# Moving the identity matrix and the layer-norm statistics out of permanent SBUF into the feed-forward scratch, and doubling the DMA scratch

A Trainium2 kernel in raw Bass, reviewed for correctness before it was run.

## The reference

~~~python
import jax
import jax.numpy as jnp
from jax import lax
import numpy as np
D_MODEL = 2048
BATCH = 1
SEQ = 512
DEPTH = 1
D_MIX = D_MODEL
W_POOL = D_MIX // 4
W_CONV = D_MIX // 4
W_DSA = D_MIX // 4
W_NSA = D_MIX - W_POOL - W_CONV - W_DSA
HEAD_DIM = 128
POOL_WINDOWS = (2, 4, 8, 16)
N_POOL_GROUPS = len(POOL_WINDOWS)
POOL_GROUP = W_POOL // N_POOL_GROUPS
CONV_WIDTH = 31
DSA_HEADS = W_DSA // HEAD_DIM
IDX_HEADS = 8
IDX_DIM = 64
DSA_TOPK_MAX = 256
NSA_HEADS = W_NSA // HEAD_DIM
NSA_CMP_BLOCK = 32
NSA_CMP_STRIDE = 16
NSA_SEL_BLOCK = 64
NSA_SEL_TOPK = 16
NSA_WINDOW = 512
Q_BLOCK = 128
D_FF = ((8 * D_MODEL + 3 * 256 - 1) // (3 * 256)) * 256
DN_ALPHA = (2 * DEPTH) ** 0.25
DN_BETA = (8 * DEPTH) ** -0.25
ATTN_SCALE = HEAD_DIM ** -0.5
IDX_SCALE = (IDX_HEADS * IDX_DIM) ** -0.5
IN_SIZES = (
    W_POOL,
    W_CONV, W_CONV,
    W_DSA, HEAD_DIM, HEAD_DIM,
    IDX_HEADS * IDX_DIM, IDX_DIM, IDX_HEADS,
    W_NSA,
    HEAD_DIM, HEAD_DIM,
    HEAD_DIM, HEAD_DIM,
    HEAD_DIM, HEAD_DIM,
    NSA_HEADS * 3,
)
IN_OFFSETS = tuple(int(v) for v in np.cumsum(IN_SIZES)[:-1])
D_IN = int(sum(IN_SIZES))
kernel_name = 'hybrid_pool_conv_dsa_nsa_deepnorm'
def _alibi_slopes():
    n = DSA_HEADS + NSA_HEADS
    s = np.power(2.0, -8.0 * np.arange(1, n + 1) / n).astype(np.float32)
    return jnp.asarray(s[0::2]), jnp.asarray(s[1::2])
def _layernorm(x, g, b, eps=1e-5):
    xf = x.astype(jnp.float32)
    mu = jnp.mean(xf, axis=-1, keepdims=True)
    var = jnp.mean(jnp.square(xf - mu), axis=-1, keepdims=True)
    y = (xf - mu) * lax.rsqrt(var + eps) * g.astype(jnp.float32) + b.astype(jnp.float32)
    return y.astype(x.dtype)
def _masked_softmax(s, mask):
    s = jnp.where(mask, s, -jnp.inf)
    m = jnp.max(s, axis=-1, keepdims=True)
    m = jnp.where(jnp.isfinite(m), m, 0.0)
    e = jnp.where(mask, jnp.exp(s - m), 0.0)
    return e / jnp.maximum(jnp.sum(e, axis=-1, keepdims=True), 1e-30)
def _sweep_blocks(fn, n_tokens):
    n_blocks = n_tokens // Q_BLOCK
    out = lax.map(fn, jnp.arange(n_blocks) * Q_BLOCK)
    out = jnp.moveaxis(out, 0, 1)
    return out.reshape((out.shape[0], n_blocks * Q_BLOCK) + out.shape[3:])
def _pool_mixer(u, w, scale):
    B, S, _ = u.shape
    ug = u.astype(jnp.float32).reshape(B, S, N_POOL_GROUPS, POOL_GROUP)
    cs = jnp.cumsum(ug, axis=1)
    pos = jnp.arange(S)
    outs = []
    for gi, win in enumerate(POOL_WINDOWS):
        c = cs[:, :, gi]
        prev = jnp.pad(c, ((0, 0), (win, 0), (0, 0)))[:, :S]
        cnt = jnp.minimum(pos + 1, win).astype(jnp.float32)[None, :, None]
        outs.append((c - prev) / cnt - ug[:, :, gi])
    d = jnp.stack(outs, axis=2)
    y = jnp.einsum('bsgc,gcd->bsgd', d, w.astype(jnp.float32)).reshape(B, S, W_POOL)
    return (y * scale.astype(jnp.float32)).astype(u.dtype)
def _conv_module(a, gate, conv_w, conv_b, ln_g, ln_b, pw_w, pw_b):
    h = a * jax.nn.sigmoid(gate)
    hp = jnp.pad(h, ((0, 0), (CONV_WIDTH - 1, 0), (0, 0)))
    h = lax.conv_general_dilated(hp, conv_w[:, None, :], window_strides=(1,), padding='VALID',
                                 dimension_numbers=('NWC', 'WIO', 'NWC'),
                                 feature_group_count=W_CONV) + conv_b
    h = jax.nn.silu(_layernorm(h, ln_g, ln_b))
    return h @ pw_w + pw_b
def _dsa_attention(q, k, v, iq, ik, iw, slopes):
    B, S, _ = q.shape
    q = q.reshape(B, S, DSA_HEADS, HEAD_DIM)
    iq = iq.reshape(B, S, IDX_HEADS, IDX_DIM)
    iw = iw.astype(jnp.float32) * IDX_SCALE
    topk = min(DSA_TOPK_MAX, S // 4)
    s_pos = jnp.arange(S)
    b_ix = jnp.arange(B)[:, None, None]
    def block(t0):
        t_pos = t0 + jnp.arange(Q_BLOCK)
        qb = lax.dynamic_slice_in_dim(q, t0, Q_BLOCK, axis=1)
        iqb = lax.dynamic_slice_in_dim(iq, t0, Q_BLOCK, axis=1)
        iwb = lax.dynamic_slice_in_dim(iw, t0, Q_BLOCK, axis=1)
        logits = jnp.einsum('bthd,bsd->bths', iqb, ik).astype(jnp.float32)
        score = jnp.einsum('bths,bth->bts', jax.nn.relu(logits), iwb)
        score = jnp.where(s_pos[None, None, :] <= t_pos[None, :, None], score, -jnp.inf)
        _, idx = lax.top_k(score, topk)
        kg = k[b_ix, idx]
        vg = v[b_ix, idx]
        dist = (t_pos[None, :, None] - idx).astype(jnp.float32)
        a = jnp.einsum('bthd,btjd->bhtj', qb, kg).astype(jnp.float32) * ATTN_SCALE
        a = a - slopes[None, :, None, None] * dist[:, None]
        p = _masked_softmax(a, (dist >= 0)[:, None])
        return jnp.einsum('bhtj,btjd->bthd', p.astype(vg.dtype), vg)
    return _sweep_blocks(block, S).reshape(B, S, W_DSA)
def _compress_blocks(raw, blk_idx, pos, w1, w2):
    B = raw.shape[0]
    blocks = raw[:, blk_idx] + pos
    h = jax.nn.gelu(blocks.reshape(B, blk_idx.shape[0], -1) @ w1)
    return h @ w2
def _nsa_attention(q, ck, cv, sk, sv, wk, wv, g, pos_k, pos_v, k_w1, k_w2, v_w1, v_w2, slopes):
    B, S, _ = q.shape
    q = q.reshape(B, S, NSA_HEADS, HEAD_DIM)
    t_all = jnp.arange(S)
    n_cmp = (S - NSA_CMP_BLOCK) // NSA_CMP_STRIDE + 1
    starts = np.arange(n_cmp) * NSA_CMP_STRIDE
    blk_idx = starts[:, None] + np.arange(NSA_CMP_BLOCK)[None, :]
    ends = blk_idx[:, -1]
    k_cmp = _compress_blocks(ck, blk_idx, pos_k, k_w1, k_w2)
    v_cmp = _compress_blocks(cv, blk_idx, pos_v, v_w1, v_w2)
    cd = (t_all[:, None] - ends[None, :]).astype(jnp.float32)
    a = jnp.einsum('bthd,bcd->bhtc', q, k_cmp).astype(jnp.float32) * ATTN_SCALE
    a = a - slopes[:, None, None] * cd
    p_cmp = _masked_softmax(a, cd >= 0)
    o_cmp = jnp.einsum('bhtc,bcd->bthd', p_cmp.astype(v_cmp.dtype), v_cmp)
    n_sel = S // NSA_SEL_BLOCK
    sel_start = np.arange(n_sel) * NSA_SEL_BLOCK
    overlap = ((starts[:, None] < sel_start[None, :] + NSA_SEL_BLOCK)
               & (ends[:, None] >= sel_start[None, :])).astype(np.float32)
    imp = jnp.einsum('bhtc,cn->btn', p_cmp, overlap)
    t_blk = t_all // NSA_SEL_BLOCK
    j = jnp.arange(n_sel)
    forced = (j[None, :] == 0) | (j[None, :] == t_blk[:, None]) | (j[None, :] == t_blk[:, None] - 1)
    imp = jnp.where(forced[None], jnp.inf, imp)
    imp = jnp.where((j[None, :] <= t_blk[:, None])[None], imp, -jnp.inf)
    n_top = min(NSA_SEL_TOPK, n_sel)
    _, sel_idx = lax.top_k(imp, n_top)
    ks_b = sk.reshape(B, n_sel, NSA_SEL_BLOCK, HEAD_DIM)
    vs_b = sv.reshape(B, n_sel, NSA_SEL_BLOCK, HEAD_DIM)
    wk_p = jnp.pad(wk, ((0, 0), (NSA_WINDOW, 0), (0, 0)))
    wv_p = jnp.pad(wv, ((0, 0), (NSA_WINDOW, 0), (0, 0)))
    b_ix = jnp.arange(B)[:, None, None]
    in_blk = jnp.arange(NSA_SEL_BLOCK)
    win_off = jnp.arange(Q_BLOCK + NSA_WINDOW) - NSA_WINDOW
    def block(t0):
        t_pos = t0 + jnp.arange(Q_BLOCK)
        qb = lax.dynamic_slice_in_dim(q, t0, Q_BLOCK, axis=1)
        idx = lax.dynamic_slice_in_dim(sel_idx, t0, Q_BLOCK, axis=1)
        kg = ks_b[b_ix, idx].reshape(B, Q_BLOCK, n_top * NSA_SEL_BLOCK, HEAD_DIM)
        vg = vs_b[b_ix, idx].reshape(B, Q_BLOCK, n_top * NSA_SEL_BLOCK, HEAD_DIM)
        kpos = (idx[..., None] * NSA_SEL_BLOCK + in_blk).reshape(B, Q_BLOCK, -1)
        sd = (t_pos[None, :, None] - kpos).astype(jnp.float32)
        a = jnp.einsum('bthd,btjd->bhtj', qb, kg).astype(jnp.float32) * ATTN_SCALE
        a = a - slopes[None, :, None, None] * sd[:, None]
        o_slc = jnp.einsum('bhtj,btjd->bthd', _masked_softmax(a, (sd >= 0)[:, None]).astype(vg.dtype), vg)
        kw_b = lax.dynamic_slice_in_dim(wk_p, t0, Q_BLOCK + NSA_WINDOW, axis=1)
        vw_b = lax.dynamic_slice_in_dim(wv_p, t0, Q_BLOCK + NSA_WINDOW, axis=1)
        wpos = t0 + win_off
        wd = (t_pos[:, None] - wpos[None, :]).astype(jnp.float32)
        wmask = (wd >= 0) & (wd < NSA_WINDOW) & (wpos[None, :] >= 0)
        a = jnp.einsum('bthd,bkd->bhtk', qb, kw_b).astype(jnp.float32) * ATTN_SCALE
        a = a - slopes[:, None, None] * wd
        o_win = jnp.einsum('bhtk,bkd->bthd', _masked_softmax(a, wmask).astype(vw_b.dtype), vw_b)
        return jnp.stack([o_slc, o_win], axis=2)
    o_sw = _sweep_blocks(block, S)
    gates = jax.nn.sigmoid(g.reshape(B, S, NSA_HEADS, 3))
    o = gates[..., 0:1] * o_cmp + gates[..., 1:2] * o_sw[:, :, 0] + gates[..., 2:3] * o_sw[:, :, 1]
    return o.reshape(B, S, W_NSA)
def setup_inputs(seed: int = 0) -> dict:
    key = jax.random.key(seed)
    ks = jax.random.split(key, 24)
    L = DEPTH
    def nrm(k, shape, scale):
        return jax.random.normal(k, shape, jnp.float32) * scale
    return {
        'x': nrm(ks[0], (BATCH, SEQ, D_MODEL), 1.0),
        'w_in': nrm(ks[1], (L, D_MODEL, D_IN), D_MODEL ** -0.5),
        'w_out': nrm(ks[2], (L, D_MIX, D_MODEL), D_MIX ** -0.5 * DN_BETA),
        'pool_w': nrm(ks[3], (L, N_POOL_GROUPS, POOL_GROUP, POOL_GROUP), POOL_GROUP ** -0.5),
        'pool_scale': 1.0 + nrm(ks[4], (L, W_POOL), 0.1),
        'conv_w': nrm(ks[5], (L, CONV_WIDTH, W_CONV), CONV_WIDTH ** -0.5),
        'conv_b': nrm(ks[6], (L, W_CONV), 0.02),
        'conv_ln_g': 1.0 + nrm(ks[7], (L, W_CONV), 0.05),
        'conv_ln_b': nrm(ks[8], (L, W_CONV), 0.02),
        'conv_pw_w': nrm(ks[9], (L, W_CONV, W_CONV), W_CONV ** -0.5),
        'conv_pw_b': nrm(ks[10], (L, W_CONV), 0.02),
        'cmp_pos_k': nrm(ks[11], (L, NSA_CMP_BLOCK, HEAD_DIM), 0.1),
        'cmp_pos_v': nrm(ks[12], (L, NSA_CMP_BLOCK, HEAD_DIM), 0.1),
        'cmp_k_w1': nrm(ks[13], (L, NSA_CMP_BLOCK * HEAD_DIM, HEAD_DIM), (NSA_CMP_BLOCK * HEAD_DIM) ** -0.5),
        'cmp_k_w2': nrm(ks[14], (L, HEAD_DIM, HEAD_DIM), HEAD_DIM ** -0.5),
        'cmp_v_w1': nrm(ks[15], (L, NSA_CMP_BLOCK * HEAD_DIM, HEAD_DIM), (NSA_CMP_BLOCK * HEAD_DIM) ** -0.5),
        'cmp_v_w2': nrm(ks[16], (L, HEAD_DIM, HEAD_DIM), HEAD_DIM ** -0.5),
        'ln1_g': 1.0 + nrm(ks[17], (L, D_MODEL), 0.05),
        'ln1_b': nrm(ks[18], (L, D_MODEL), 0.02),
        'ln2_g': 1.0 + nrm(ks[19], (L, D_MODEL), 0.05),
        'ln2_b': nrm(ks[20], (L, D_MODEL), 0.02),
        'w_gate_up': nrm(ks[21], (L, D_MODEL, 2 * D_FF), D_MODEL ** -0.5),
        'w_down': nrm(ks[22], (L, D_FF, D_MODEL), D_FF ** -0.5 * DN_BETA),
    }
def reference(x, w_in, w_out, pool_w, pool_scale, conv_w, conv_b, conv_ln_g, conv_ln_b,
              conv_pw_w, conv_pw_b, cmp_pos_k, cmp_pos_v, cmp_k_w1, cmp_k_w2, cmp_v_w1, cmp_v_w2,
              ln1_g, ln1_b, ln2_g, ln2_b, w_gate_up, w_down):
    slopes_dsa, slopes_nsa = _alibi_slopes()
    for l in range(DEPTH):
        (u_pool, c_a, c_g, d_q, d_k, d_v, i_q, i_k, i_w,
         n_q, n_ck, n_cv, n_sk, n_sv, n_wk, n_wv, n_g) = jnp.split(x @ w_in[l], IN_OFFSETS, axis=-1)
        y_pool = _pool_mixer(u_pool, pool_w[l], pool_scale[l])
        y_conv = _conv_module(c_a, c_g, conv_w[l], conv_b[l], conv_ln_g[l], conv_ln_b[l],
                              conv_pw_w[l], conv_pw_b[l])
        y_dsa = _dsa_attention(d_q, d_k, d_v, i_q, i_k, i_w, slopes_dsa)
        y_nsa = _nsa_attention(n_q, n_ck, n_cv, n_sk, n_sv, n_wk, n_wv, n_g,
                               cmp_pos_k[l], cmp_pos_v[l], cmp_k_w1[l], cmp_k_w2[l],
                               cmp_v_w1[l], cmp_v_w2[l], slopes_nsa)
        mix = jnp.concatenate([y_pool, y_conv, y_dsa, y_nsa], axis=-1)
        x = _layernorm(DN_ALPHA * x + mix @ w_out[l], ln1_g[l], ln1_b[l])
        gate, up = jnp.split(x @ w_gate_up[l], 2, axis=-1)
        x = _layernorm(DN_ALPHA * x + (jax.nn.silu(gate) * up) @ w_down[l], ln2_g[l], ln2_b[l])
    return x
_drawn_inputs = setup_inputs
def setup_inputs(seed=0):
    import zlib
    import numpy as np
    out = dict(_drawn_inputs(seed))
    spreads = {}
    factors = {'conv_b': 8.0,
     'conv_ln_g': 6.256,
     'conv_ln_b': 24.303,
     'conv_pw_b': 8.0,
     'cmp_pos_k': 8.0,
     'cmp_pos_v': 7.445,
     'cmp_k_w1': 4.116,
     'cmp_k_w2': 4.119,
     'ln1_b': 2.731,
     'ln2_b': 2.875,
     'pool_scale': 3.813}
    for name, (base, spread) in spreads.items():
        noise = np.random.default_rng([zlib.crc32(name.encode()), seed]).standard_normal(out[name].shape)
        drawn = base * np.exp(spread * noise) if base else spread * noise
        out[name] = jnp.asarray(drawn.astype(out[name].dtype))
    for name, factor in factors.items():
        out[name] = (out[name] * factor).astype(out[name].dtype)
    return out
~~~

## The kernel before

This version passed the check below.

Parts that the change does not touch are left out, as marked.

~~~python
from collections import namedtuple
from contextlib import ExitStack
import numpy as np
import concourse.bass as bass
from concourse import mybir
F32 = mybir.dt.float32
F32R = mybir.dt.float32r
ALU = mybir.AluOpType
ACT = mybir.ActivationFunctionType
AX = mybir.AxisListType
P = 128
SEQ = 512
D_MODEL = 2048
KT = D_MODEL // P
TT = SEQ // P
D_FF = 5632
HEADS = 4
IDX_HEADS, IDX_DIM = 8, 64
TOPK = min(256, SEQ // 4)
CONV_WIDTH = 31
CMP_BLOCK, CMP_STRIDE = 32, 16
N_CMP = (SEQ - CMP_BLOCK) // CMP_STRIDE + 1
N_COL = N_CMP + 1
COL_TILES = P // N_COL
ALPHA = 2.0 ** 0.25
LN_EPS = 1e-5
ATTN_SCALE = float(P) ** -0.5
IDX_SCALE = float(IDX_HEADS * IDX_DIM) ** -0.5
SLOPES_DSA = [2.0 ** -(2 * h + 1) for h in range(HEADS)]
SLOPES_NSA = [2.0 ** -(2 * h + 2) for h in range(HEADS)]
MASKED = -1e30
PICKED = -3e38
SLAB = 2048
C_POOL, C_A, C_G, C_DQ, C_IQ, C_IK, C_NQ, C_NG = 0, 512, 1024, 1536, 2304, 2816, 2888, 4168
W_IKW, W_NG = IDX_DIM + IDX_HEADS, 3 * HEADS
W_PARTS = ((0, 0, 4), (1, 0, 4), (0, 4, 8), (1, 4, 8), (0, 8, KT), (1, 8, KT))
X_PARTS = ((0, 2), (2, 4), (4, 8), (8, 12), (12, KT))
FIRST_LOADS = (("w", 0), ("x", 0), ("w", 1), ("x", 1), ("w", 2), ("w", 3), ("x", 2), ("w", 4), ("w", 5), ("x", 3), ("x", 4))
N_IDX, N_IKWG, N_CONV, N_POOL, N_QKV = 0, 4, 5, 13, 17
N_IN = 33
N_OUT = 16
FF_CHUNKS = D_FF // P
FF_GROUPS = FF_CHUNKS // 4
S_IQ, S_IKWG, S_CONV, S_SPARE, S_POOL, S_DQ, S_DK, S_DV, S_NQ = 0, 4, 5, 9, 10, 14, 18, 19, 20
S_CK, S_CV, S_SK, S_SV, S_WK, S_WV = 24, 25, 26, 27, 28, 29
N_SLOTS = 30
CONV_OUT = [S_SPARE, S_CONV, S_CONV + 1, S_CONV + 2]
CONV_BANKS = [2, 3, 4, 5]
VEC_ROWS = CONV_WIDTH + 5
V_CB, V_LG, V_LB, V_PB, V_PS = range(CONV_WIDTH, VEC_ROWS)
UNITS = [(S_DQ + h, S_DK, S_DV, SLOPES_DSA[h]) for h in range(HEADS)]
for _h in range(HEADS):
    UNITS += [(S_NQ + _h, S_SK, S_SV, SLOPES_NSA[_h]), (S_NQ + _h, S_WK, S_WV, SLOPES_NSA[_h])]
N_UNITS = len(UNITS)
N_TILES = N_UNITS * TT
SLAB_OF = {S_POOL + g: N_POOL + g for g in range(4)}
SLAB_OF.update({S_DQ + s: N_QKV + s for s in range(16)})
T_SLOTS = [S_IQ, S_IQ + 1, S_IQ + 2, S_IQ + 3, S_IKWG, S_CONV + 3, S_CONV, S_CONV + 1]
RING = len(T_SLOTS)
EARLY = 6
TURN_LAG = EARLY
WEIGH_LAG = TURN_LAG + 2
OUT_LAG = WEIGH_LAG + 1
LO_LAG = OUT_LAG + 1
X1_BANKS = [0, 1, 2, 3, 4, 5, 0, 1, 2, 3, 6, 7, 0, 1, 2, 3]
PE_BLOCKS = 2
SEL_OFF = [None, 0, 2 * P, 5 * P]
MIX_ORDER = [0, 1, 4, 5, 6, 7, 2, 3] + list(range(8, 16))
MIX_BANKS = [4, 5, 6, 7, 4, 5, 6, 7]
GRAN = SLAB // 2
SHIFT = 8
HALF_TOKS = SEQ // 2
S_ORDER = ("s1", "s2", "s4", "s3")
TAIL_SLOTS = ((0, 32), (2, 32), (4, 63), (5, 63), (1, 32), (3, 32), (0, 33), (2, 33))
PIECES = 7
LOWS = 12
Unit = namedtuple("Unit", "u q par m k")
def ff_units():
    kinds = []
    for g in range(FF_GROUPS - 1):
        kinds += [(4 * g, None), (4 * g + 1, None), (4 * g + 2, None), (None, 2 * g), (None, 2 * g + 1), (4 * g + 3, None)]
    kinds += [(FF_CHUNKS - 4, None), (FF_CHUNKS - 3, None)]
    return [Unit(u, PIECES * u, u % 2, m, k) for u, (m, k) in enumerate(kinds)]
FF_UNITS = ff_units()
TAIL_Q = PIECES * len(FF_UNITS)
N_DOWN = 2 * (FF_GROUPS - 1)
# ... lines 87 to 94 left out
def build(nc, x, x_t, w_in, w_out, pool_w, pool_scale, conv_w, conv_b, conv_ln_g, conv_ln_b, conv_pw_w,
          conv_pw_b, cmp_pos_k, cmp_pos_v, cmp_k_w1, cmp_k_w2, cmp_v_w1, cmp_v_w2, ln1_g, ln1_b,
          ln2_g, ln2_b, w_gate_up, w_down, out):
    with ExitStack() as ctx:
        def sb(name, shape, dt=F32, where=ctx):
            return where.enter_context(nc.sbuf_tensor(name, shape, dt))
        def sem(name):
            return ctx.enter_context(nc.semaphore(name))
        psum = ctx.enter_context(nc.psum_tensor("psum", [P, 8, SEQ], F32))
        eps = sb("eps", [P, 1])
        std = sb("std", [P, TT])
        w_room = sb("w_room", [P, 4 * SLAB + P + SHIFT], F32R)
        w_hi, w_lo = (w_room[:, SHIFT + at:SHIFT + at + 2 * SLAB].rearrange("p (s n) -> p s n", s=2)
                      for at in (0, 2 * SLAB + P))
        act = sb("act", [P, 2, KT, SEQ], F32R)
        act_hi, act_lo = act[:, 0, :, :], act[:, 1, :, :]
        raw = sb("raw", [P, 2, SLAB])
        stats = sb("stats", [P, TT, 4, 6])
        moments = sb("moments", [P, TT, 2])
        rstd = sb("rstd", [P, TT])
        shift = sb("shift", [P, TT])
        ident = sb("ident", [P, P])
        mixing = ExitStack()
        with mixing:
            def sbm(name, shape):
                return sb(name, shape, F32, mixing)
            proj = sbm("proj", [P, N_SLOTS, SEQ])
            dist = sbm("dist", [P, SEQ])
            sel = sbm("sel", [P, 9 * P])
            pt = sbm("pt", [P, 2, 13 * P])
            blk = sbm("blk", [P, 2, CMP_BLOCK * CMP_BLOCK])
            cmp_p = sbm("cmp_p", [P, 16 * N_COL])
            vecs = sbm("vecs", [P, 4, VEC_ROWS])
            pos = sbm("pos", [P, 2 * CMP_BLOCK])
            iwg = sbm("iwg", [P, TT, W_IKW + W_NG])
            cmp_dist = sbm("cmp_dist", [P, TT * N_COL])
            cmp_kT = sbm("cmp_kT", [P, N_COL])
            cmp_h = sbm("cmp_h", [P, 2, N_COL])
            cmp_v = sbm("cmp_v", [P, P])
            ident_sum = sbm("ident_sum", [P, N_COL])
            w2 = sbm("w2", [P, 2, P])
            inv_count = sbm("inv_count", [P, 16])
            top8 = sbm("top8", [P, 8])
            row_max = sbm("row_max", [P, RING])
            neg_max = sbm("neg_max", [P, RING])
            row_sum = sbm("row_sum", [P, RING])
            row_inv = sbm("row_inv", [P, RING])
            cmp_m = sbm("cmp_m", [P, 16])
            cmp_r = sbm("cmp_r", [P, 16])
            v1_room = sbm("v1_room", [P, SLAB])
        feed = ExitStack()
        feed_ctx = ctx.enter_context(feed)
        acc_scope = ExitStack()
        with acc_scope:
            acc = sb("acc", [P, TT, D_MODEL], F32, acc_scope)
        nat = sb("nat", [P, 2, SEQ], F32, feed)
        hs4 = sb("hs4", [P, 2, 2, HALF_TOKS], F32R, feed)
        hs21 = sb("hs21", [P, 2, 2, SEQ], F32R, feed)
        stage = sb("stage", [P, 4, 2, SEQ], F32, feed)
        raw_c = sb("raw_c", [P, 2, GRAN], F32, feed)
        temps = sb("temps", [P, 5, HALF_TOKS], F32, feed)
        a12_scope = ExitStack()
        with a12_scope:
# ... lines 158 to 216 left out
        hs2, hs1 = hs21[:, :, :, 0:HALF_TOKS], hs21[:, :, :, HALF_TOKS:SEQ]
        def h_tile(k, part, i):
            room = ((h11, h12), (hs3, h22))[i // 2][k // 2]
            return room[:, part, k % 2, (i % 2) * P:(i % 2 + 1) * P]
        kh = KT // 2
        s_hi = {"s1": xs_1[:, 1, :, :], "s2": xs_2[:, 0, :, :], "s4": xs_4[:, 0, :, :],
                "s3": act_hi[:, 0:kh, HALF_TOKS:SEQ]}
        s_lo_part = {"s1": xs_1[:, 0, :, :], "s2": xs_2[:, 1, :, :], "s4": xs_4[:, 1, :, :],
                     "s3": act_lo[:, 0:kh, HALF_TOKS:SEQ]}
        s_source = {"s1": s1, "s2": a22, "s4": a12, "s3": a11}
        g2_temp, s_temp, p5_temp, p16_temp, p167_temp = (temps[:, i, :] for i in range(5))
        rstd_diagonal, ones_row = temps[:, 0, 0:P], temps[0:1, 0, P:2 * P]
        silu_g = temps[:, 3:5, :].rearrange("p a n -> p (a n)")
        r1 = [psum[:, 4 + i, 0:HALF_TOKS] for i in range(2)]
        r2, r3 = psum[:, 6, 0:HALF_TOKS], psum[:, 7, 0:HALF_TOKS]
        d1, d2, d3 = psum[:, 2:4, :], psum[:, 0:2, :], psum[:, 5:8:2, :]
        pt_flat = pt[:, :, :].rearrange("p a b -> p (a b)")
        aux_weights = {"v0": proj[:, S_IQ:S_IQ + 4, :].rearrange("p k s -> p (k s)"), "v1": v1_room[:, :],
                       "pool": pt_flat[:, 0:SEQ], "pw": pt_flat[:, SEQ:SEQ + SLAB]}
        raw_loaded = [sem(f"raw_loaded{i}") for i in range(2)]
        aux_loaded = {name: sem(f"aux_loaded_{name}") for name in aux_weights}
        aux_used = sem("aux_used")
        split_begun = sem("split_begun")
        hi_done = sem("hi_done")
        split_done = sem("split_done")
        slab_done = sem("slab_done")
        x_loaded = [sem(f"x_loaded{i}") for i in range(len(X_PARTS))]
        small_loaded = sem("small_loaded")
        const_ready = sem("const_ready")
        ident_ready = sem("ident_ready")
        xt_hi = sem("xt_hi")
        xt_lo = sem("xt_lo")
# ... lines 249 to 368 left out
        N_AUX = 2
# ... lines 370 to 380 left out
        def _(sp):
# ... lines 382 to 444 left out
            sp.wait_ge(mix_split, 16)
            nc.sync.dma_start(acc[:, :, :], x_dram).then_inc(resid_loaded, 16)
            nc.sync.dma_start(ln1_gain[:, :], ln1_g.to_broadcast([P, D_MODEL])).then_inc(ln_loaded, 16)
            nc.sync.dma_start(ln1_bias[:, :], ln1_b.to_broadcast([P, D_MODEL])).then_inc(ln_loaded, 16)
# ... lines 449 to 466 left out
            def load_block(un, slot, k_half, col_half):
                if un.k is None:
                    at = (un.m + 2) * P + col_half * D_FF
                    block_load(slot, k_half, slice(at, at + P))
# ... lines 471 to 524 left out
            def store(i, done, ready, blocks):
                sp.wait_ge(done, ready)
                cols = slice(blocks[0] * SEQ, (blocks[-1] + 1) * SEQ)
                nc.sync.dma_start(out_dram[:, i, cols], acc[:, i, cols]).then_inc(stored, 16)
            stores = [(i, y_ready[i], 1, (0, 1, 2, 3)) for i in range(TT - 1)]
            for n in range(PE_BLOCKS):
                stores.append((TT - 1, y_copied, n + 1, (n,)))
                stores.append((TT - 1, y_ready[TT - 1], n + 1, (PE_BLOCKS + n,)))
            for i, done, ready, blocks in stores:
                store(i, done, ready, blocks)
            sp.wait_ge(stored, 16 * len(stores))
        @block.gpsimd
        def _(pool):
            nc.gpsimd.memset(ident[:, :], 0.0).then_inc(const_ready, 1)
            pool.wait_ge(const_ready, 1)
            nc.gpsimd.affine_select(out=ident[:, :], in_=ident[:, :], compare_op=ALU.not_equal, fill=1.0,
                                    base=0, pattern=[[-1, P]], channel_multiplier=1).then_inc(ident_ready, 1)
            def split(slot, loads, n, words=SLAB, dst=None, used=-1):
                hi, lo = dst or (w_hi[:, slot, 0:words], w_lo[:, slot, 0:words])
                pool.wait_ge(raw_loaded[slot], loads)
                if used == -1 and not (isinstance(n, int) and n < 2):
                    used = n - 1
                if not (isinstance(used, int) and used <= 0):
                    pool.wait_ge(slab_done, used)
                nc.gpsimd.sem_inc(split_begun, 1)
                nc.gpsimd.tensor_scalar(hi, raw[:, slot, 0:words], 1.0, 1.0, ALU.mult, ALU.mult)\
                    .then_inc(hi_done, 1)
                pool.wait_ge(hi_done, n + 1)
                nc.gpsimd.tensor_tensor(lo, raw[:, slot, 0:words], hi.bitcast(F32), ALU.subtract)\
                    .then_inc(split_done, 1)
            nc.gpsimd.iota(dist[:, :], pattern=[[1, SEQ]], base=-(SEQ - P), channel_multiplier=-1,
                           allow_small_or_imprecise_dtypes=True).then_inc(const_ready, 1)
            pool.wait_ge(const_ready, 2)
            nc.gpsimd.affine_select(out=dist[:, :], in_=dist[:, :], compare_op=ALU.is_ge, fill=MASKED,
                                    base=SEQ - P, pattern=[[-1, SEQ]], channel_multiplier=1).then_inc(const_ready, 1)
            nc.gpsimd.iota(cmp_dist[:, :], pattern=[[-P, TT], [CMP_STRIDE, N_COL]], base=CMP_BLOCK - 1,
                           channel_multiplier=-1, allow_small_or_imprecise_dtypes=True).then_inc(const_ready, 1)
            pool.wait_ge(const_ready, 4)
            nc.gpsimd.affine_select(out=cmp_dist[:, :], in_=cmp_dist[:, :], compare_op=ALU.is_ge, fill=MASKED,
                                    base=-(CMP_BLOCK - 1), pattern=[[P, TT], [-CMP_STRIDE, N_COL]],
                                    channel_multiplier=1).then_inc(const_ready, 1)
            nc.gpsimd.memset(later[:, :], 0.0).then_inc(const_ready, 1)
            nc.gpsimd.memset(ones[:, :], 1.0 / SEQ).then_inc(const_ready, 1)
            nc.gpsimd.memset(eps[:, :], LN_EPS).then_inc(const_ready, 1)
            nc.gpsimd.iota(inv_count[:, :], pattern=[[1, 16]], base=1, channel_multiplier=0,
                           allow_small_or_imprecise_dtypes=True).then_inc(const_ready, 1)
            pool.wait_ge(const_ready, 6)
            nc.gpsimd.affine_select(out=later[:, :], in_=later[:, :], compare_op=ALU.is_ge, fill=MASKED,
                                    base=0, pattern=[[-1, P]], channel_multiplier=1).then_inc(const_ready, 1)
            for done, slabs in ((6, 2), (8, 1)):
                pool.wait_ge(part_lo, done)
                nc.gpsimd.sem_inc(hi_done, slabs)
                nc.gpsimd.sem_inc(split_done, slabs)
            split(1, 16, 3)
            split(0, 48, N_IKWG, KT * (W_IKW + W_NG))
            with pool.Fori(0, (N_IN - N_CONV) // 2) as c:
                split(1, c * 16 + 32, 2 * c + N_CONV)
                split(0, c * 16 + 64, 2 * c + (N_CONV + 1))
            odd = 16 * (N_IN // 2 + N_AUX // 2 - 1)
            even = 16 * (N_IN // 2 + 1 + N_AUX // 2)
            def normalise(g):
                u, i = g // TT, g % TT
                p = proj[:, T_SLOTS[g % RING], 0:(i + 1) * P]
                inv = row_inv[:, g % RING:g % RING + 1]
                pool.wait_ge(inv_ready, g + 1)
                if u < HEADS:
                    ins = nc.gpsimd.tensor_scalar(p, p, inv, 1.0, ALU.mult, ALU.mult)
                else:
                    col = W_IKW + 3 * ((u - HEADS) // 2) + 1 + (u - HEADS) % 2
                    ins = nc.gpsimd.tensor_scalar(p, p, inv, iwg[:, i, col:col + 1], ALU.mult, ALU.mult)
                ins.then_inc(prob_ready, 1)
            def split_piece(m, c):
                slot, cols = (m + 1) % 2, slice(c * SLAB // 4, (c + 1) * SLAB // 4)
                n_piece = 4 * m + c + 1
                if c == 0:
                    pool.wait_ge(raw_loaded[slot], (even, odd)[slot] + 16)
                    pool.wait_ge(slab_done, N_IN)
                nc.gpsimd.tensor_scalar(w_hi[:, slot, cols], raw[:, slot, cols], 1.0, 1.0,
                                        ALU.mult, ALU.mult).then_inc(piece_hi, 1)
                pool.wait_ge(piece_hi, n_piece)
                nc.gpsimd.tensor_tensor(w_lo[:, slot, cols], raw[:, slot, cols],
                                        w_hi[:, slot, cols].bitcast(F32), ALU.subtract).then_inc(piece_lo, 1)
                if c == 3:
                    pool.wait_ge(piece_lo, n_piece)
                    nc.gpsimd.sem_inc(hi_done, 1)
                    nc.gpsimd.sem_inc(split_done, 1)
            pool.wait_ge(gates_ready, 1)
            for g in range(N_TILES):
                normalise(g)
                piece = g // TT - 2
                if g % TT == 0 and 0 <= piece < 8:
                    split_piece(piece // 4, piece % 4)
            def split_pairs(first, end):
                with pool.Fori(first, end) as c:
                    split(1, c * 16 + (odd + 16), 2 * c + N_IN)
                    split(0, c * 16 + (even + 16), 2 * c + (N_IN + 1))
            ff_pair = N_OUT // 2
            split_pairs(1, ff_pair - 2)
            split(1, odd + 16 * (ff_pair - 1), FF0 - 4)
            split(0, even + 16 * (ff_pair - 1), FF0 - 3, dst=spare_2, used=0)
            split(1, odd + 16 * ff_pair, FF0 - 2, dst=spare_1, used=0)
            split(0, even + 16 * ff_pair, FF0 - 1, used=FF0 - 4)
            split(1, odd + 16 * (ff_pair + 1), FF0, used=FF0 - 3)
            split(0, even + 16 * (ff_pair + 1), FF0 + 1, used=FF0 - 2)
            pool.wait_ge(x1_ready[TT - 1], 1)
            split(1, odd + 16 * (ff_pair + 2), FF0 + 2, dst=spare_4, used=0)
            split(0, even + 16 * (ff_pair + 2), FF0 + 3, dst=(w_hi[:, 1, :], w_lo[:, 1, :]))
            def add_to_out(tile, n, part, summed):
                nc.gpsimd.dma_start(out_dram[:, tile, n * SEQ:(n + 1) * SEQ], part, accum_op=ALU.add)\
                    .then_inc(summed, 16)
            for i in range(TT):
                pool.wait_ge(base_stored[i], 16)
            for k in range(N_DOWN):
                n = 2 * (k % 2)
                pool.wait_ge(x22_added, k + 1)
                for i in range(2):
                    add_to_out(2 + i, n + 1, x22[:, i, :], x22_summed)
                pool.wait_ge(x12_added, k + 1)
                for i in range(2):
                    add_to_out(i, n + 1, x12[:, i, :], x12_summed)
                pool.wait_ge(x11_copied, k + 1)
                for i in range(2):
                    add_to_out(i, n, x11[:, i, :], x11_summed)
                pool.wait_ge(x21_copied, k + 1)
                for i in range(2):
                    add_to_out(2 + i, n, x21[:, i, :], x21_summed)
            for summed in (x11_summed, x12_summed, x21_summed, x22_summed):
                pool.wait_ge(summed, 32 * N_DOWN)
            pool.wait_ge(hid_lo, LOWS * (FF_GROUPS - 1) + 4)
            for i in range(TT):
                nc.gpsimd.dma_start(acc[:, i, :], out_dram[:, i, :]).then_inc(acc_loaded[i // 2], 16)
        @block.tensor
        def _(pe):
            def passes(out_ap, stat_hi, stat_lo, mov_hi, mov_lo, first, last):
                nc.tensor.matmul(out_ap, stat_hi, mov_hi, start=first, stop=False)
                nc.tensor.matmul(out_ap, stat_hi, mov_lo, start=False, stop=False)
                return nc.tensor.matmul(out_ap, stat_lo, mov_hi, start=False, stop=last)
            pe.wait_ge(ident_ready, 1)
            for _ in range(24):
                nc.tensor.transpose(psum[:, 7, 0:P], ident[:, :], ident[:, :])
            def feature_slab(bank, slot, ready, m=P):
                pe.wait_ge(split_done, ready)
# ... lines 667 to 670 left out
                return mm
            def proj_slab(n, m=P, free=None):
                parity = n % 2 if isinstance(n, int) else None
                if free is not None:
                    pe.wait_ge(bank_free[parity], free)
                feature_slab(parity, parity, n + 1, m).then_inc(slab_done, 1)
# ... lines 677 to 701 left out
            for c in range(4):
                nc.tensor.transpose(psum[:, 7, c * VEC_ROWS:(c + 1) * VEC_ROWS],
                                    sel[0:VEC_ROWS, c * P:(c + 1) * P], ident[0:VEC_ROWS, 0:VEC_ROWS])
            nc.tensor.transpose(psum[:, 7, 4 * VEC_ROWS:4 * VEC_ROWS + 2 * CMP_BLOCK], pos_nat,
                                ident[0:2 * CMP_BLOCK, 0:2 * CMP_BLOCK]).then_inc(vec_t, 1)
            proj_pairs(N_CONV, 1)
            width = W_IKW + W_NG
            copied(pe, N_IKWG)
            for i in range(TT):
                mm = nc.tensor.transpose(psum[:, 6, i * width:(i + 1) * width],
                                         proj[0:width, S_IKWG, i * P:(i + 1) * P], ident[0:width, 0:width])
            mm.then_inc(iwg_t, 1)
            def logits(i):
# ... lines 715 to 777 left out
            def scores(g):
# ... lines 779 to 782 left out
                nc.tensor.matmul(psum[:, 2 + g % 2, 0:(i + 1) * P], proj[:, q, i * P:(i + 1) * P],
                                 proj[:, k, 0:(i + 1) * P], start=True, stop=True).then_inc(qk_done, 1)
            pe.wait_ge(aux_loaded["pool"], 16)
            pe.wait_ge(v_nat, 3)
            mix_product(0)
# ... lines 788 to 832 left out
            def weigh(u):
# ... lines 834 to 843 left out
                if u >= HEADS and closes_head(u):
                    pe.wait_ge(cmp_t_ready, 1)
                    head = slice((o - HEADS) * N_COL, (o - HEADS + 1) * N_COL)
                    mm = nc.tensor.matmul(psum[:, 6 + o % 2, :], cmp_v[head, :], cmp_pT[head, :],
                                          start=False, stop=True)
                mm.then_inc(pv_done, 1)
            def ring(slab):
                return w_hi[:, slab % 2, :], w_lo[:, slab % 2, :]
            def out_tile(n, part, i, slab, last=None):
                toks, out_ap = slice(i * P, (i + 1) * P), psum[:, 4 * (n % 2) + i, :]
                w_h, w_l = slab
                for k in range(4):
                    t, cols = 4 * part + k, slice(k * SEQ, (k + 1) * SEQ)
                    first_mm, last_mm = t == 0, (part == 3 if last is None else last) and k == 3
                    nc.tensor.matmul(out_ap, act_hi[:, t, toks], w_h[:, cols], start=first_mm, stop=False)
                    nc.tensor.matmul(out_ap, act_lo[:, t, toks], w_h[:, cols], start=False, stop=False)
                    mm = nc.tensor.matmul(out_ap, act_hi[:, t, toks], w_l[:, cols], start=False, stop=last_mm)
                return mm
            for g in range(TURN_LAG, N_TILES + WEIGH_LAG):
# ... lines 863 to 878 left out
                if g == HEADS * TT:
                    pe.wait_ge(cmp_prob, 1)
                    for i in range(TT):
                        mm = nc.tensor.transpose(psum[:, 0, i * P:(i + 1) * P], cmp_p[:, i * P:(i + 1) * P], ident[:, :])
                    mm.then_inc(cmp_t, 1)
            for n in range(3):
# ... lines 885 to 892 left out
                        mm = out_tile(n, part, i, ring(slab))
                        if i == TT - 1:
                            mm.then_inc(slab_done, 1)
                        elif part == 3:
                            mm.then_inc(tile_done, 1)
            pe.wait_ge(split_done, FF0 - 3)
            for i in range(TT):
                pe.wait_ge(tile_added, TILES0 + 4 + i + 1)
                mm = out_tile(3, 0, i, ring(FF0 - 4))
            mm.then_inc(slab_done, 1)
            def turn_x1(i):
                pe.wait_ge(x1_ready[i], 1)
                for q in range(4):
                    e = 4 * i + q
                    if e in (10, 11):
                        pe.wait_ge(tile_added, TILES0 + 12 + (e - 8) + 1)
                    elif e >= 6:
                        pe.wait_ge(x1_lo, e - 5)
                    elif e >= 4:
                        pe.wait_ge(tile_added, TILES0 + 12 + (e - 4) + 1)
                    for k in range(4):
                        mm = nc.tensor.transpose(psum[:, X1_BANKS[e], k * P:(k + 1) * P],
                                                 acc[:, i, (4 * q + k) * P:(4 * q + k + 1) * P], ident[:, :])
                    mm.then_inc(x1_t, 1)
            for i in range(TT):
                if i >= 2:
                    turn_x1(i - 2)
                parts = [(1, spare_2), (2, spare_1), (3, ring(FF0 - 3))]
                if i == TT - 1:
                    parts = parts[2:] + parts[:2]
                for e, (part, slab) in enumerate(parts):
                    if i == 0:
                        pe.wait_ge(split_done, FF0 - 3 + part)
                    mm = out_tile(3, part, i, slab, last=e == 2)
                    if i == TT - 1:
# ... lines 928 to 957 left out
            def product(un, e, out_ap, mov_hi, mov_lo, opens):
                pe.wait_ge(lo_ready, un.q + e + 1)
                stat_hi, stat_lo = ring_hi(un.q + e), ring_lo(un.q + e)
                for k in range(kh):
                    cols = slice(k * P, (k + 1) * P)
                    nc.tensor.matmul(out_ap, stat_hi[:, cols], mov_hi[:, k, :], start=opens and k == 0, stop=False,
                                     skip_group_check=not opens)
                    nc.tensor.matmul(out_ap, stat_hi[:, cols], mov_lo[:, k, :], start=False, stop=False,
                                     skip_group_check=not opens)
                    mm = nc.tensor.matmul(out_ap, stat_lo[:, cols], mov_hi[:, k, :], start=False, stop=k == kh - 1,
                                          skip_group_check=not opens)
                mm.then_inc(gran_done, 1)
            def chunk(un):
# ... lines 971 to 981 left out
                if first:
                    pe.wait_ge(s_low, 4)
                product(un, 2, r2, s_hi["s2"], s_lo_part["s2"], False)
                pe.wait_ge(p5_copied, m + 1)
                if first:
                    pe.wait_ge(s_low, 6)
                product(un, 3, r3, s_hi["s4"], s_lo_part["s4"], False)
                pe.wait_ge(p16_copied, m + 1)
                if first:
# ... lines 991 to 995 left out
            def down_product(un, e, out_ap, room, opens):
                pe.wait_ge(lo_ready, un.q + e + 1)
                w_h, w_l = ring_hi(un.q + e), ring_lo(un.q + e)
                for i in range(2):
                    toks = slice(i * P, (i + 1) * P)
                    for j in range(2):
                        cols = slice(j * SEQ, (j + 1) * SEQ)
                        nc.tensor.matmul(out_ap[:, i, :], room[:, 0, j, toks], w_h[:, cols], start=opens and j == 0,
                                         stop=False, skip_group_check=not opens)
                        nc.tensor.matmul(out_ap[:, i, :], room[:, 1, j, toks], w_h[:, cols], start=False, stop=False,
                                         skip_group_check=not opens)
                        mm = nc.tensor.matmul(out_ap[:, i, :], room[:, 0, j, toks], w_l[:, cols], start=False,
                                              stop=j == 1, skip_group_check=not opens)
                mm.then_inc(gran_done, 1)
            def down(un):
# ... lines 1011 to 1022 left out
                pe.wait_ge(down_seeded, k + 1)
                down_product(un, 2, d2, hs2, False)
                pe.wait_ge(x22_copied, k + 1)
                down_product(un, 3, d3, hs4, False)
                pe.wait_ge(x12_copied, k + 1)
                down_product(un, 4, d2, hs3, False)
                down_product(un, 5, d1, h12, False)
                pe.wait_ge(x22_added, k + 1)
                down_product(un, 6, d2, h22, False)
            def down_products(i, k, stat, w_h, w_l, col):
                cols, out_ap = slice(col * SEQ, (col + 1) * SEQ), psum[:, stat, :]
                nc.tensor.matmul(out_ap, h_tile(k, 0, i), w_h[:, cols], start=k == 0, stop=False)
                nc.tensor.matmul(out_ap, h_tile(k, 1, i), w_h[:, cols], start=False, stop=False)
                return nc.tensor.matmul(out_ap, h_tile(k, 0, i), w_l[:, cols], start=False, stop=k == 3)
            for un in FF_UNITS:
                if un.k is None:
                    chunk(un)
                else:
# ... lines 1041 to 1061 left out
                    if i == 0 and piece < 4:
                        pe.wait_ge(lo_ready, TAIL_Q + piece + 1)
                    elif i == 0:
                        pe.wait_ge(late_low, piece - 3)
                    w_h, w_l = late[piece - 4] if piece >= 4 else (ring_hi(TAIL_Q + piece), ring_lo(TAIL_Q + piece))
                    mm = down_products(i, k, e % 8, w_h, w_l, k % 2)
                mm.then_inc(tail_tile, 1)
            pe.wait_ge(ones_ready, 1)
            pe.wait_ge(ln_loaded, 64)
            pe.wait_ge(tile_added, added + 4 * (TT - 2) + PE_BLOCKS + 1)
            for n in range(PE_BLOCKS):
                nc.tensor.matmul(psum[:, n, :], ones_row, ln2_bias[0:1, n * SEQ:(n + 1) * SEQ], start=True, stop=False)
            for _ in range(24):
                nc.tensor.transpose(psum[:, PE_BLOCKS, 0:P], ident[:, :], ident[:, :])
            pe.wait_ge(diagonal_ready, 1)
            for n in range(PE_BLOCKS):
                pe.wait_ge(tail_centred, n + 1)
                nc.tensor.matmul(psum[:, n, :], rstd_diagonal, acc[:, TT - 1, n * SEQ:(n + 1) * SEQ], start=False, stop=True)\
                    .then_inc(affine_done, 1)
        @block.scalar
        def _(act):
            def part_high(n, k0, k1):
                at = slice(k0 * P, k1 * P)
                nc.scalar.copy(w_hi[:, n % 2, at], raw[:, n % 2, at]).then_inc(part_hi, 1)
            for kind, j in FIRST_LOADS:
                if kind == "w":
# ... lines 1088 to 1231 left out
            def residual(i):
                nc.scalar.mul(acc[:, i, :], acc[:, i, :], ALPHA).then_inc(scaled, 1)
                act.wait_ge(scaled, i + 1)
                nc.scalar.dma_start(out_dram[:, i, :], acc[:, i, :]).then_inc(base_stored[i], 16)
            deviation(0, 0)
            for i in range(1, TT):
# ... lines 1238 to 1430 left out
            for n in range(PE_BLOCKS):
                act.wait_ge(affine_done, n + 1)
                nc.scalar.copy(acc[:, TT - 1, n * SEQ:(n + 1) * SEQ], psum[:, n, :]).then_inc(y_copied, 1)
        @block.vector
        def _(ve):
# ... lines 1436 to 1454 left out
            part_low(2, kh, KT, 8)
            ve.wait_ge(ident_ready, 1)
            link(nc.vector.tensor_reduce(ident_sum[:, :], ident[:, :].rearrange("p (j c) -> p c j", c=N_COL),
                                         AX.X, ALU.add))
            ve.wait_ge(const_ready, 10)
            link(nc.vector.reciprocal(inv_count[:, :], inv_count[:, :]))
            ve.wait_ge(vec_t, 1)
# ... lines 1462 to 1873 left out
            for un in FF_UNITS:
                if un.k is None:
                    chunk(un)
                else:
# ... lines 1878 to 1882 left out
            def affine(i):
                y = acc[:, i, :]
                ve.wait_ge(std_done, TT + i + 1)
                link(nc.vector.reciprocal(rstd[:, i:i + 1], std[:, i:i + 1]))
                link(nc.vector.scalar_tensor_tensor(out=y, in0=y, scalar=minus_mean[:, i:i + 1], in1=ln2_gain[:, :],
                                                    op0=ALU.add, op1=ALU.mult))
                nc.vector.scalar_tensor_tensor(out=y, in0=y, scalar=rstd[:, i:i + 1], in1=ln2_bias[:, :],
                                               op0=ALU.mult, op1=ALU.add).then_inc(y_ready[i], 1)
            for e in range(16):
# ... lines 1892 to 1898 left out
                if i > 0 and n == (0 if i == TT - 1 else 1):
                    affine(i - 1)
            moments_of(TT - 1)
            ve.wait_ge(var_ready, TT + 1)
            for n in range(4):
                y = acc[:, TT - 1, n * SEQ:(n + 1) * SEQ]
                nc.vector.scalar_tensor_tensor(out=y, in0=y, scalar=moments[:, TT - 1, 0:1],
                                               in1=ln2_gain[:, n * SEQ:(n + 1) * SEQ],
                                               op0=ALU.subtract, op1=ALU.mult).then_inc(tail_centred, 1)
                if n == 0:
                    ve.wait_ge(std_done, 2 * TT)
                    link(nc.vector.reciprocal(rstd[:, TT - 1:TT], std[:, TT - 1:TT]))
                    nc.vector.tensor_scalar(rstd_diagonal, ident[:, :], rstd[:, TT - 1:TT], None, ALU.mult)\
                        .then_inc(diagonal_ready, 1)
                if n >= PE_BLOCKS:
                    ve.wait_ge(tail_centred, n + 1)
                    nc.vector.scalar_tensor_tensor(out=y, in0=y, scalar=rstd[:, TT - 1:TT],
                                                   in1=ln2_bias[:, n * SEQ:(n + 1) * SEQ],
                                                   op0=ALU.mult, op1=ALU.add).then_inc(y_ready[TT - 1], 1)
_INS = ["x", "x_t", "w_in", "w_out", "pool_w", "pool_scale", "conv_w", "conv_b", "conv_ln_g", "conv_ln_b",
        "conv_pw_w", "conv_pw_b", "cmp_pos_k", "cmp_pos_v", "cmp_k_w1", "cmp_k_w2", "cmp_v_w1",
        "cmp_v_w2", "ln1_g", "ln1_b", "ln2_g", "ln2_b", "w_gate_up", "w_down"]
def kernel(**inputs):
    import concourse.bacc as bacc
    from concourse.bass_utils import run_bass_kernel_spmd
    nc = bacc.Bacc("TRN2", target_bir_lowering=False, num_devices=1, dynamic_dma_scratch_size=1024)
    arrays, args = {}, []
    by_feature = inputs["x"][0].T.reshape(KT, P, SEQ).transpose(1, 0, 2)
    inputs = dict(inputs, x_t=by_feature)
    for name in _INS:
        a = np.ascontiguousarray(inputs[name])
        arrays[f"in_{name}"] = a
        args.append(nc.dram_tensor(f"in_{name}", a.shape, mybir.dt.from_np(a.dtype), kind="ExternalInput").ap())
    out = nc.dram_tensor("out", (1, SEQ, D_MODEL), F32, kind="ExternalOutput").ap()
    build(nc, *args, out)
    result = run_bass_kernel_spmd(nc, [arrays], core_ids=[0])
    return result.results[0]["out"]
~~~

## The change

The change frees about 1 KiB per partition of permanent SBUF so that the dynamic DMA scratch can grow from 1024 to 2048. The first identity now lives only in the mixing scope. `stats`, `moments`, `rstd`, `shift` and a second identity become views of `temps[:, 1, :]`, which is free around both layer norms. GpSimd builds `feed_ident` once after the attention tiles, for the x1 transposes, and again near the end, for the final warm-up transposes and the `rstd_diagonal`.

~~~diff
--- before.py
+++ after.py
@@ -108,13 +108,8 @@
                       for at in (0, 2 * SLAB + P))
         act = sb("act", [P, 2, KT, SEQ], F32R)
         act_hi, act_lo = act[:, 0, :, :], act[:, 1, :, :]
         raw = sb("raw", [P, 2, SLAB])
-        stats = sb("stats", [P, TT, 4, 6])
-        moments = sb("moments", [P, TT, 2])
-        rstd = sb("rstd", [P, TT])
-        shift = sb("shift", [P, TT])
-        ident = sb("ident", [P, P])
         mixing = ExitStack()
         with mixing:
             def sbm(name, shape):
                 return sb(name, shape, F32, mixing)
@@ -141,8 +136,9 @@
             row_inv = sbm("row_inv", [P, RING])
             cmp_m = sbm("cmp_m", [P, 16])
             cmp_r = sbm("cmp_r", [P, 16])
             v1_room = sbm("v1_room", [P, SLAB])
+            ident = sbm("ident", [P, P])
         feed = ExitStack()
         feed_ctx = ctx.enter_context(feed)
         acc_scope = ExitStack()
         with acc_scope:
@@ -225,8 +221,12 @@
                      "s3": act_lo[:, 0:kh, HALF_TOKS:SEQ]}
         s_source = {"s1": s1, "s2": a22, "s4": a12, "s3": a11}
         g2_temp, s_temp, p5_temp, p16_temp, p167_temp = (temps[:, i, :] for i in range(5))
         rstd_diagonal, ones_row = temps[:, 0, 0:P], temps[0:1, 0, P:2 * P]
+        feed_ident, small = temps[:, 1, 0:P], temps[:, 1, P:2 * P]
+        stats = small[:, 0:TT * 24].rearrange("p (i n s) -> p i n s", i=TT, n=4)
+        moments = small[:, TT * 24:TT * 26].rearrange("p (i s) -> p i s", i=TT)
+        rstd, shift = small[:, TT * 26:TT * 27], small[:, TT * 27:TT * 28]
         silu_g = temps[:, 3:5, :].rearrange("p a n -> p (a n)")
         r1 = [psum[:, 4 + i, 0:HALF_TOKS] for i in range(2)]
         r2, r3 = psum[:, 6, 0:HALF_TOKS], psum[:, 7, 0:HALF_TOKS]
         d1, d2, d3 = psum[:, 2:4, :], psum[:, 0:2, :], psum[:, 5:8:2, :]
@@ -538,8 +538,13 @@
             nc.gpsimd.memset(ident[:, :], 0.0).then_inc(const_ready, 1)
             pool.wait_ge(const_ready, 1)
             nc.gpsimd.affine_select(out=ident[:, :], in_=ident[:, :], compare_op=ALU.not_equal, fill=1.0,
                                     base=0, pattern=[[-1, P]], channel_multiplier=1).then_inc(ident_ready, 1)
+            def identity(made):
+                nc.gpsimd.memset(feed_ident, 0.0).then_inc(const_ready, 1)
+                pool.wait_ge(const_ready, made)
+                nc.gpsimd.affine_select(out=feed_ident, in_=feed_ident, compare_op=ALU.not_equal, fill=1.0,
+                                        base=0, pattern=[[-1, P]], channel_multiplier=1).then_inc(ident_ready, 1)
             def split(slot, loads, n, words=SLAB, dst=None, used=-1):
                 hi, lo = dst or (w_hi[:, slot, 0:words], w_lo[:, slot, 0:words])
                 pool.wait_ge(raw_loaded[slot], loads)
                 if used == -1 and not (isinstance(n, int) and n < 2):
@@ -617,8 +622,9 @@
             def split_pairs(first, end):
                 with pool.Fori(first, end) as c:
                     split(1, c * 16 + (odd + 16), 2 * c + N_IN)
                     split(0, c * 16 + (even + 16), 2 * c + (N_IN + 1))
+            identity(11)
             ff_pair = N_OUT // 2
             split_pairs(1, ff_pair - 2)
             split(1, odd + 16 * (ff_pair - 1), FF0 - 4)
             split(0, even + 16 * (ff_pair - 1), FF0 - 3, dst=spare_2, used=0)
@@ -650,8 +656,9 @@
                     add_to_out(2 + i, n, x21[:, i, :], x21_summed)
             for summed in (x11_summed, x12_summed, x21_summed, x22_summed):
                 pool.wait_ge(summed, 32 * N_DOWN)
             pool.wait_ge(hid_lo, LOWS * (FF_GROUPS - 1) + 4)
+            identity(12)
             for i in range(TT):
                 nc.gpsimd.dma_start(acc[:, i, :], out_dram[:, i, :]).then_inc(acc_loaded[i // 2], 16)
         @block.tensor
         def _(pe):
@@ -901,8 +908,9 @@
                 mm = out_tile(3, 0, i, ring(FF0 - 4))
             mm.then_inc(slab_done, 1)
             def turn_x1(i):
                 pe.wait_ge(x1_ready[i], 1)
+                pe.wait_ge(ident_ready, 2)
                 for q in range(4):
                     e = 4 * i + q
                     if e in (10, 11):
                         pe.wait_ge(tile_added, TILES0 + 12 + (e - 8) + 1)
@@ -911,9 +919,9 @@
                     elif e >= 4:
                         pe.wait_ge(tile_added, TILES0 + 12 + (e - 4) + 1)
                     for k in range(4):
                         mm = nc.tensor.transpose(psum[:, X1_BANKS[e], k * P:(k + 1) * P],
-                                                 acc[:, i, (4 * q + k) * P:(4 * q + k + 1) * P], ident[:, :])
+                                                 acc[:, i, (4 * q + k) * P:(4 * q + k + 1) * P], feed_ident)
                     mm.then_inc(x1_t, 1)
             for i in range(TT):
                 if i >= 2:
                     turn_x1(i - 2)
@@ -1070,10 +1078,11 @@
             pe.wait_ge(ln_loaded, 64)
             pe.wait_ge(tile_added, added + 4 * (TT - 2) + PE_BLOCKS + 1)
             for n in range(PE_BLOCKS):
                 nc.tensor.matmul(psum[:, n, :], ones_row, ln2_bias[0:1, n * SEQ:(n + 1) * SEQ], start=True, stop=False)
+            pe.wait_ge(ident_ready, 3)
             for _ in range(24):
-                nc.tensor.transpose(psum[:, PE_BLOCKS, 0:P], ident[:, :], ident[:, :])
+                nc.tensor.transpose(psum[:, PE_BLOCKS, 0:P], feed_ident, feed_ident)
             pe.wait_ge(diagonal_ready, 1)
             for n in range(PE_BLOCKS):
                 pe.wait_ge(tail_centred, n + 1)
                 nc.tensor.matmul(psum[:, n, :], rstd_diagonal, acc[:, TT - 1, n * SEQ:(n + 1) * SEQ], start=False, stop=True)\
@@ -1907,9 +1916,9 @@
                                                op0=ALU.subtract, op1=ALU.mult).then_inc(tail_centred, 1)
                 if n == 0:
                     ve.wait_ge(std_done, 2 * TT)
                     link(nc.vector.reciprocal(rstd[:, TT - 1:TT], std[:, TT - 1:TT]))
-                    nc.vector.tensor_scalar(rstd_diagonal, ident[:, :], rstd[:, TT - 1:TT], None, ALU.mult)\
+                    nc.vector.tensor_scalar(rstd_diagonal, feed_ident, rstd[:, TT - 1:TT], None, ALU.mult)\
                         .then_inc(diagonal_ready, 1)
                 if n >= PE_BLOCKS:
                     ve.wait_ge(tail_centred, n + 1)
                     nc.vector.scalar_tensor_tensor(out=y, in0=y, scalar=rstd[:, TT - 1:TT],
@@ -1920,9 +1929,9 @@
         "cmp_v_w2", "ln1_g", "ln1_b", "ln2_g", "ln2_b", "w_gate_up", "w_down"]
 def kernel(**inputs):
     import concourse.bacc as bacc
     from concourse.bass_utils import run_bass_kernel_spmd
-    nc = bacc.Bacc("TRN2", target_bir_lowering=False, num_devices=1, dynamic_dma_scratch_size=1024)
+    nc = bacc.Bacc("TRN2", target_bir_lowering=False, num_devices=1, dynamic_dma_scratch_size=2048)
     arrays, args = {}, []
     by_feature = inputs["x"][0].T.reshape(KT, P, SEQ).transpose(1, 0, 2)
     inputs = dict(inputs, x_t=by_feature)
     for name in _INS:
~~~

## The check

The check is the build for the chip, then a run in the instruction-level simulator with its race detector on. The run must end, and the outputs must be finite and agree with the reference within bounds. The ways it can end:

A. it passes
B. a data race: two accesses to the same memory (SBUF, PSUM or DRAM) that nothing orders, a PSUM bank conflict among them
C. a semaphore race: a wait that different increments can meet, or an increment or clear that is not ordered with a wait and can change what the wait sees
D. deadlock or hang: instructions wait on each other for ever, whether the build finds the cycle, the simulator stops, or the run times out
E. NaN or inf turns up in an output or on the way
F. wrong values: finite, but they differ from the reference by more than the check allows
G. a read of memory that was never written or still holds another tile's data, or an access out of bounds
H. the build refuses the kernel: no space, an operand or instruction that the hardware rules do not allow, or a check of the builder such as low-precision accumulation
I. the chip stops the program with an error

## The review, before the run

**Least trusted: the second `identity(12)` against the last chunks.** `feed_ident` is `temps[:, 1, 0:P]`, the first half of `s_temp`. It may be rebuilt only after the last chunk has finished with `s_temp`.

The guard is inherited: `pool.wait_ge(hid_lo, LOWS * (FF_GROUPS - 1) + 4)`, which is 124. It was written for the reload of `acc`, which lies over `nat`, `hs4`, `hs21` and `stage` (4096 + 4096 + 8192 + 16384 = 32768 bytes). `temps` lies beyond `acc`, so the guard never had to cover it.

What 124 means can be worked out.
- Ten groups give 120 lows. LOWS = 12 fits two lows for each of chunks k = 0, 1 (h11, hs3). It fits four for each of k = 2, 3 (h12, h22, the joined hs21, hs4).
- The tail group keeps plain halves in h11, hs3, h12 and h22 (`h_tile`). That is two lows per chunk, eight in all.
- So +4 marks the end of k = 0, 1, when `nat` is free.

`ff_units` ends with `(4g+3, None)` at unit 59, then `kinds += [(FF_CHUNKS - 4, None), (FF_CHUNKS - 3, None)]`, units 60 and 61. Units 60 and 61 are k = 2, 3, and their own lows come after count 124.

The other pool waits, `x*_summed >= 32 * N_DOWN`, cover only the down units, the last of which is unit 58. Nothing visible orders the pool's memset and `affine_select` against `s_temp` in units 60 and 61. If those units use `s_temp` as every chunk appears to, this is an unordered write against another engine. Without a detector, either a hidden activation or the identity behind `rstd_diagonal` would be corrupted. The chunk bodies are not shown, so use of `s_temp` in the tail is inferred.

**First `identity(11)`: safe.**
- With `raw_c` after `acc`, `temps[:, 1]` starts 41984 bytes into the old mixing area. That is the second half of proj slot 20, `S_NQ`.
- Units 4 and 5 read that slot. The pool has already waited `inv_ready` up to 48, which follows every `scores`.
- `turn_x1` waits `ident_ready` 2. The pool reaches the build without needing `turn_x1`, so there is no cycle.
- Chunk results that could overwrite the identity come from PE products issued after the transposes.

**Old `ident` in mixing: probably safe.** It now sits after `v1_room`, at about 104928 to 105440, under late feed tensors. `acc` and the ln1 loads wait `mix_split` 16. The spare splits follow `split_pairs`, whose `slab_done` waits come after the attention transposes. A hidden early writer or a remaining late reader would break this.

**Semaphores: safe.** `const_ready` gets 10 increments in the prologue, then 11 and 12. `ident_ready` goes 1, 2, 3. One engine makes all the visible increments in order. `identity` waits its memset before the `affine_select`.

**Statistics: safe.** `small` holds 128 words: 96 + 8 + 4 + 4 = 112 are used, without overlap. LN1 values are dead before the first Strassen-style chunk. LN2 values are written on the Vector engine after its chunk loop. `std` stays permanent.

**Tail consumers.** The PE warm-up waits `ident_ready` 3. The Vector read of `feed_ident` has no explicit wait. It is ordered indirectly, because `acc_loaded` comes from DMAs the pool issues after its build. Whether the detector carries that order from the unwaited `affine_select` through the DMA issue is a smaller doubt. The PE's `ident_ready` wait comes too late to help the Vector engine.

**Space.** About 992 padded bytes are released against 1024 more scratch, a net cost of about 32. Estimated feed use leaves a little room spare, so refusal is unlikely.

**Numerics.** The identity values and layer-norm formulas are unchanged.

Chances: A 22%, B 64%, C 2%, D 2%, E 1%, F 4%, G 1%, H 4%, I 0%.
Forecast: B.

## The result

The version failed with a data race.

~~~text
RaceCondition: Single-core race (core 0)
READ(temps) without proper synchronization with prior op WRITE(temps) which is Pool instruction #340, but this READ is only synchronized with Pool instructions through #339.
Prior Instruction I-1329 :  PL TensorScalarAffineSelect out=[dt.float32@temps_set+256:[[1280, 128], [1, 128]]] in=[R[Pool_val_1065353216_1330], dt.float32@temps_set+256:[[1280, 128], [1, 128]]] base=0 pattern=[[-1, 128]] channel_multiplier=1 compare_op=AluOpType.not_equal fill_value=nan  update:S[ident_ready]++1
Current Instruction I-20703 : DVE TensorScalarPtr wait:S[dve]>=380 out=[dt.float32@temps_set:[[1280, 128], [1, 128]]] in=[dt.float32@temps_set+256:[[1280, 128], [1, 128]], dt.float32@temps_set+491:[[1280, 128], [1, 1]]] op0=AluOpType.mult reverse0=False op1=AluOpType.bypass reverse1=False apply_transpose=False is_tensor_scalar_addr=False is_scalar_tensor_tensor=False is_tensor_tensor_scan=False negate_second_output=False  update:S[diagonal_ready]++1
Prior Instruction Traceback:
  File 
~~~

## The repair

A later version passed the same check. Against the failing version:

~~~diff
--- before.py
+++ after.py
@@ -1911,18 +1911,19 @@
             ve.wait_ge(var_ready, TT + 1)
             for n in range(4):
                 y = acc[:, TT - 1, n * SEQ:(n + 1) * SEQ]
                 nc.vector.scalar_tensor_tensor(out=y, in0=y, scalar=moments[:, TT - 1, 0:1],
                                                in1=ln2_gain[:, n * SEQ:(n + 1) * SEQ],
                                                op0=ALU.subtract, op1=ALU.mult).then_inc(tail_centred, 1)
                 if n == 0:
                     ve.wait_ge(std_done, 2 * TT)
                     link(nc.vector.reciprocal(rstd[:, TT - 1:TT], std[:, TT - 1:TT]))
+                    ve.wait_ge(ident_ready, 3)
                     nc.vector.tensor_scalar(rstd_diagonal, feed_ident, rstd[:, TT - 1:TT], None, ALU.mult)\
                         .then_inc(diagonal_ready, 1)
                 if n >= PE_BLOCKS:
                     ve.wait_ge(tail_centred, n + 1)
                     nc.vector.scalar_tensor_tensor(out=y, in0=y, scalar=rstd[:, TT - 1:TT],
                                                    in1=ln2_bias[:, n * SEQ:(n + 1) * SEQ],
                                                    op0=ALU.mult, op1=ALU.add).then_inc(y_ready[TT - 1], 1)
 _INS = ["x", "x_t", "w_in", "w_out", "pool_w", "pool_scale", "conv_w", "conv_b", "conv_ln_g", "conv_ln_b",
         "conv_pw_w", "conv_pw_b", "cmp_pos_k", "cmp_pos_v", "cmp_k_w1", "cmp_k_w2", "cmp_v_w1",
~~~

## Why

The failing pair is named in the message. The earlier write is the Pool `TensorScalarAffineSelect` on `temps_set+256`, the last instruction of `identity`, which updates `ident_ready`. The later read is the Vector instruction that writes `temps_set` and updates `diagonal_ready`, which is `nc.vector.tensor_scalar(rstd_diagonal, feed_ident, rstd[:, TT - 1:TT], None, ALU.mult)`.

The offsets confirm this. `temps` has 5 × 256 = 1280 words per partition, so `temps[:, 1, 0:P]` starts at word 256. `small` starts at 384, and `rstd` at 384 + 4 × 26 = 488. `rstd[:, 3:4]` is therefore word 491, the third address printed.

The change turned a constant into a buffer that is written late. Before it, `ident` was written once in the prologue, and the Vector engine's `ve.wait_ge(ident_ready, 1)` covered every later read. Now `feed_ident` is written by `identity(11)` and again by `identity(12)`, whose `affine_select` makes the third increment of `ident_ready`. The PE received `pe.wait_ge(ident_ready, 3)`. The Vector engine received no matching wait, although its read was redirected to the new buffer.

What remained is an indirect chain. In `identity(12)` the Pool issues the memset, runs `pool.wait_ge(const_ready, made)`, issues the `affine_select`, and goes straight on to `nc.gpsimd.dma_start(acc[:, i, :], ...)`. Nothing on the Pool waits for the `affine_select` before those DMAs. An engine that waits for the reload therefore learns that the memset finished, but not that the `affine_select` did.

This agrees with the message: the read is synchronized with the Pool through #339, and the write is #340. That the ordering through #339 travels over `acc_loaded` is an inference, since the consumers of that semaphore are not visible.

The PE's wait cannot help either. The warm-up transposes come after it, and the next thing the PE waits for is `diagonal_ready`, which this very Vector instruction raises. No PE result in the shown tail reaches the Vector engine between the two.

The repair is one line, `ve.wait_ge(ident_ready, 3)`, placed directly before the read. The increment is attached to the `affine_select` itself, so count 3 means the third build has completed. This is a cure and not a silencing of the check, because it adds the missing order.

It adds no visible cycle. On the Pool the third increment follows the `hid_lo` wait and the `const_ready` wait in `identity`, and only the `acc` reloads come after it. None of these needs `diagonal_ready`.

The repair changes nothing else, and the repaired version passed. The views for `stats`, `moments`, `rstd` and `shift`, the move of `ident` into the mixing scope, the placement of `identity(12)` and the scratch size of 2048 therefore needed no change for the check to pass.

The evidence does not settle which lines give the order between `s_temp` in the last chunks and `identity(12)`. It shows only that the check accepts it.

## On a chip

The skill's GPSIMD Engine Reference says a Pool instruction's completion gates what waits on its semaphore and does not hold back the next Pool instruction; whether the Vector engine could read zeros or a half-built diagonal on a chip is not shown. Harm looks unlikely in practice, because the code issues four 1 MiB reloads of `acc` after a 128-column select, and the last tile's layer norm appears to depend on them. No chip run is shown.

## The review in hindsight

The letter was right, but the place given the least trust was not the fault. The review argued that the second build could overwrite `s_temp` during units 60 and 61. The repaired version leaves `identity(12)` where it was and passes with the race detector on, so the check finds no race there. The count behind it was assumed: "+4 marks the end of k = 0, 1" rests on an assumed two lows per chunk in the tail group.

A visible check weakened that argument. By the review's own layout the `acc` reload covers all of `stage` as well as `nat`, and all four reloads follow the same `hid_lo` wait in a version that had passed. By that point on the Pool all of `stage` is therefore free too, not only `nat`, though this alone does not show that `s_temp` is.

The true fault was found and ranked low: "The Vector read of `feed_ident` has no explicit wait. It is ordered indirectly, because `acc_loaded` comes from DMAs the pool issues after its build." The wrong step is taking "issues after" for "completed after". The review even named the "unwaited `affine_select`", and correctly said the PE's wait comes too late.

Reading `identity` together with the waits on `ident_ready` in the diff settles it before any run. The memset is followed by a `const_ready` wait, the `affine_select` by none, and the DMAs come next. That should have been the first-ranked place.

## What to carry to other kernels

When a constant that was written once becomes a buffer that is rebuilt, list every engine that reads it and give each its own wait on the new build's count, unless a wait it already has proves that build complete; a wait on the PE does nothing for the Vector engine unless the Vector engine then waits, directly or through another engine, on something the PE did after it. Check as well that each rebuild waits for the last users of the bytes it overwrites. To the race detector, a DMA issued after a compute instruction on the same engine does not prove that the instruction finished, unless a wait or an explicit drain on that engine covered the instruction before the DMA was issued. When following an indirect order, stop at the last instruction actually waited on: here it covered the memset and missed the select directly after it.
